# Transformer layer: gated FFN, sparse and dilated attention mixer, gated FFN

A Trainium2 kernel in Tile, and a series of changes to it. Each change is traced through the code, then its result is given.

`run` computes a gated FFN, an attention mixer and a second gated FFN; FP32 operands are split into high and low F32R parts, and `mm3` multiplies them in three matmuls on PE. `opening` starts the first FFN before its norm is known: it multiplies gain-scaled but unnormalised x, `opened["x"]`, while the row factors are computed. In the first call of `ffn`, blocks below `SCALED` multiply their banks by `opened["row"]`, and the calls of `step` write the normalised `opened["scaled"]`, which later blocks read. SBUF slots are shared by tags with fixed counts, in `SLOTS` or at the call that makes the tile, and PSUM banks rotate through `PS_TAGS`. The scheduler orders accesses by tile dependencies, and `opening` fixes the order of Activation, DVE and PE in a manual schedule.

## The inputs

The reference program's inputs, by name, type and shape:

~~~text
x: float32 [1, 512, 1024]
ffn1_pre: float32 [1, 1024]
ffn1_post: float32 [1, 1024]
ffn1_w_gate: float32 [1, 1024, 2816]
ffn1_w_up: float32 [1, 1024, 2816]
ffn1_w_down: float32 [1, 2816, 1024]
mix_pre: float32 [1, 1024]
mix_post: float32 [1, 1024]
w_in: float32 [1, 1024, 5656]
nsa_pe_k: float32 [1, 32, 64]
nsa_w_ck1: float32 [1, 2048, 256]
nsa_w_ck2: float32 [1, 256, 64]
nsa_pe_v: float32 [1, 32, 64]
nsa_w_cv1: float32 [1, 2048, 256]
nsa_w_cv2: float32 [1, 256, 64]
w_nsa_o: float32 [1, 512, 1024]
w_dil_o: float32 [1, 256, 1024]
w_mix_out: float32 [1, 1024, 1024]
ffn2_pre: float32 [1, 1024]
ffn2_post: float32 [1, 1024]
ffn2_w_gate: float32 [1, 1024, 2816]
ffn2_w_up: float32 [1, 1024, 2816]
ffn2_w_down: float32 [1, 2816, 1024]
~~~

## The kernel

This version passes the check below. Parts that the changes do not touch are left out, as marked.

~~~python
from contextlib import ExitStack
import concourse.bass as bass
import concourse.tile as tile
from concourse import mybir
from concourse.masks import make_identity
F32 = mybir.dt.float32
F32R = mybir.dt.float32r
BF16 = mybir.dt.bfloat16
I32 = mybir.dt.int32
AF = mybir.ActivationFunctionType
OP = mybir.AluOpType
AX = mybir.AxisListType
PSUM = bass.MemoryType.PSUM
P = 128
D = 1024
S = 512
KT = D // P
NT = S // P
DFF = 2816
NF = DFF // P
MIX_TAIL = 8
BUSY = 12
OPEN, SCALED = 2, 6
GATES_AHEAD = 4
LAG = 2
EPS = 1e-6
NCMP = 31
FILL = 1e36
FLOOR = 1e32
C_Q, C_KC, C_VC, C_KS, C_VS, C_KW, C_VW, C_G = 0, 512, 640, 768, 896, 1024, 1152, 1280
C_QD, C_KD, C_VD, C_GA = 1304, 2072, 2840, 3608
SLOTS = dict(x=8, Q=4, KA=4, KB=4, V=4, CP=4, W=2, SP=11, PT=8, of=2, ring=3, CB=1)
ACT_TAGS = dict(E=["Q"] * 4 + ["KA"] * 4 + ["KB"] * 4 + ["x"] * 8 + ["of"] * 2, X=["SP"] * 11,
                O=["PT"] * 8 + ["W"] * 2 + ["CB"], Y=["CP"] * 4 + ["V"] * 2)
SPLIT_TAGS = dict(X=["Q"] * 4 + ["KA"] * 2, O=["V"] * 2 + ["KA"] * 2 + ["KB"] * 4 + ["SP"] * 11 + ["PT"] * 3,
                  Y=["PT"] * 5 + ["W"] * 2 + ["CB"] + ["Q"] * 4)
HOLD_TAGS = ["W"] * 2 + ["Q"] * 4 + ["KA"] * 2 + ["V"] * 2 + ["CB", "ring"]
PS_BUFS = dict(S=3, T=2, V=1, F=2)
PS_TAGS = [t for t in PS_BUFS for _ in range(PS_BUFS[t])]
AFTER_FFN, AFTER_MIX = ("SS", "FF", "SS", "TT"), ("SS", "TT", "FF", "SV")
class Layer:
    def __init__(self, ctx, tc, a):
        self.tc, self.nc, self.a = tc, tc.nc, a
        self.pool = ctx.enter_context(tc.tile_pool(name="sb", bufs=1))
        self.psum = ctx.enter_context(tc.tile_pool(name="ps", bufs=1, space=PSUM))
        self.nps = 0
        self.consts()
    def slot(self, tag, dt=F32, shape=(P, S)):
        return self.pool.tile(list(shape), dt, name=tag + "_s", tag=tag, bufs=SLOTS[tag])
    def sbt(self, tag, shape, dt=F32, bufs=1):
        return self.pool.tile(list(shape), dt, name=tag + "_t", tag=tag, bufs=bufs)
    def bank(self, tag=None):
        if tag is None:
            tag = PS_TAGS[self.nps % 8]
            self.nps += 1
        return self.psum.tile([P, S], F32, name="pb_" + tag, tag="p" + tag, bufs=PS_BUFS[tag])
    def consts(self):
        nc, a = self.nc, self.a
        self.ident = self.sbt("ident", [P, P])
        make_identity(nc, self.ident)
        self.mhalf = self.sbt("mhalf", [P, 1])
        nc.vector.memset(self.mhalf, -0.5)
    def raw(self, src, shape):
        r = self.pool.tile([P] + list(shape), F32, name="raw", tag="raw", bufs=3)
        self.nc.sync.dma_start(r, src)
        return r
    def wpair(self, shape):
        n = 1
        for s in shape:
            n *= s
        out = []
        for tag in ("whi", "wlo"):
            w = self.pool.tile([P, 1024], F32R, name=tag, tag=tag, bufs=3)[:, :n]
            if len(shape) == 2:
                w = w.rearrange("p (a b) -> p a b", b=shape[1])
            out.append(w)
        return out
    def split(self, dsthi, dstlo, src):
        self.last_cast = self.nc.scalar.copy(dsthi, src).ins
        self.nc.vector.tensor_sub(dstlo, src, dsthi.bitcast(F32))
    def wslots(self, src, tag):
        out = [], []
        for h in range(2):
            w = [self.slot(tag, F32R).rearrange("p (k f) -> p k f", k=4) for _ in range(2)]
            self.split(w[0], w[1], src[:, 4 * h:4 * h + 4])
            for o, v in zip(out, w):
                o.extend(v[:, k] for k in range(4))
        return out
    def ktiles(self, w):
        return [[v[:, k] for k in range(KT)] for v in w]
    def wsplit(self, src, shape):
        hi, lo = self.wpair(shape)
        self.split(hi, lo, src)
        return hi, lo
    def mm3(self, out, lhi, llo, rhi, rlo, start, stop, skip=False):
        mm = self.nc.tensor.matmul
        mm(out, lhi, rhi, start=start, stop=False, skip_group_check=skip)
        mm(out, lhi, rlo, start=False, stop=False, skip_group_check=skip)
        mm(out, llo, rhi, start=False, stop=stop, skip_group_check=skip)
    def meansq(self, src, n, f=1.0, junk=None):
        if junk is None:
            junk = self.sbt("junk", [P, S], BF16)
        s = self.sbt("ss", [P, 1], bufs=8)
        self.nc.scalar.activation(junk[:, :n], src, AF.Square, scale=f * D ** -0.5, accum_out=s)
        return s
    def rstd(self, parts, f=1.0):
        nc = self.nc
        eps = f * f * EPS
        v = self.sbt("rs", [P, 1], bufs=4)
        if len(parts) == 2:
            nc.vector.tensor_scalar(v, parts[0], parts[1], eps, op0=OP.add, op1=OP.add)
        else:
            nc.vector.tensor_scalar(v, parts[0], eps, None, op0=OP.add)
        r = self.sbt("rs2", [P, 1], bufs=4)
        nc.gpsimd.tensor_tensor(out=r, in0=v, in1=self.mhalf, op=OP.pow)
        return r
    def gains(self, vecs):
        out = []
        for v in vecs:
            gs = [self.slot("CP") for _ in range(2)] if v is not None else None
            for h in range(2 if gs else 0):
                self.nc.sync.dma_start(gs[h], v[h * S:(h + 1) * S].partition_broadcast(P))
            out.append(gs)
        return out
    def row_spread(self, v, tags):
        nc = self.nc
        ones = self.sbt("ones", [1, P])
        nc.vector.memset(ones, 1.0)
        out = []
        for h in range(2):
            row = self.slot("SP")[0:1]
            nc.scalar.dma_start(row, v[h * S:(h + 1) * S].unsqueeze(0))
            b = self.bank(tags[h])
            nc.tensor.matmul(b, ones, row, start=True, stop=True)
            out.append(b)
        return out
    def new_xT(self):
        self.xht = self.sbt("xh", [P, KT, S], F32R)
        self.xlt = self.sbt("xl", [P, KT, S], F32R)
        self.xh = [self.xht[:, k] for k in range(KT)]
        self.xl = [self.xlt[:, k] for k in range(KT)]
    def squares(self, t):
        return [self.meansq(x, S) for x in self.x[2 * t:2 * t + 2]]
    def norm_steps(self, t, pre, tags):
        nc = self.nc
        xn = self.sbt("tmp", [P, D], bufs=2)
        c = slice(t * P, (t + 1) * P)
        xh, xl = self.xht, self.xlt
        pt = {}
        def scale(h, r):
            hc = slice(h * S, (h + 1) * S)
            nc.vector.scalar_tensor_tensor(xn[:, hc], self.x[2 * t + h], r, pre[h], op0=OP.mult, op1=OP.mult)
        def transpose(h):
            pt[h] = self.bank(tags[h])
            for j in range(4):
                nc.tensor.transpose(pt[h][:, j * P:(j + 1) * P], xn[:, (4 * h + j) * P:(4 * h + j + 1) * P], self.ident)
        def cast(h):
            self.last_cast = nc.scalar.copy(xh[:, 4 * h:4 * h + 4, c], pt[h].rearrange("p (j c) -> p j c", j=4)).ins
        def rest(h):
            ks = slice(4 * h, 4 * h + 4)
            nc.vector.tensor_sub(xl[:, ks, c], pt[h].rearrange("p (j c) -> p j c", j=4), xh[:, ks, c].bitcast(F32))
        return scale, transpose, cast, rest
    def norm_T(self, t, pre, tags, sq=None):
        r = self.rstd(sq or self.squares(t))
        scale, transpose, cast, rest = self.norm_steps(t, pre, tags)
        for h in range(2):
            scale(h, r)
        def transposes():
            for h in range(2):
                transpose(h)
                cast(h)
                rest(h)
        return transposes
    def down(self, acts, wload, nk, tail, tags, post, finish):
# ... lines 175 to 178 left out
        for d in range(2):
            banks = [self.bank(tag) for tag in ("STFV", "STFS")[d]]
            held = []
            def mm(t, k, w):
                c = slice(t * P, (t + 1) * P)
                hi, lo = acts[k]
                self.mm3(banks[t], hi[:, c], lo[:, c], w[0], w[1], k == 0, k == nk - 1)
            for k0 in range(0, nk, 2):
                src = wload(d, k0)
                if d == 1 and k0 >= nk - tail:
                    for j in range(2):
                        w = [self.slot(tags.pop(0), F32R) for _ in range(2)]
                        self.split(w[0], w[1], src[:, j])
                        held.append((k0 + j, w))
                else:
                    hi, lo = self.wsplit(src, [2, S])
                    for j in range(2):
                        for t in range(NT):
                            mm(t, k0 + j, (hi[:, j], lo[:, j]))
            if d == 0:
                gain = post()
                for t in range(NT):
                    ms0.append(self.meansq(banks[t], S))
                    nc.vector.tensor_mul(banks[t], banks[t], gain[0][0])
                    y0.append(banks[t])
                continue
            for t in range(NT):
                for k, w in held:
                    mm(t, k, w)
                if t in (1, 2) and self.pending:
                    self.pending.pop(0)()
                r = self.rstd([ms0[t], self.meansq(banks[t], S)])
                y1 = self.slot("ring")
                nc.vector.tensor_mul(y1, banks[t], gain[0][1])
                for x, y in ((self.x[2 * t], y0[t]), (self.x[2 * t + 1], y1)):
                    nc.vector.scalar_tensor_tensor(x, y, r, x, op0=OP.mult, op1=OP.add)
                finish(t, gain[1])
    def ffn(self, wg, wu, wd, post, finish, xsrc, aside=None, opened=None):
        nc = self.nc
        raws = {}
        first = {}
        def unit(n, f, slots=False):
            w = {"g": wg, "u": wu}[n]
            if f % 2 == 0 and not (opened and f == OPEN):
                raws[n] = self.raw(w[:, f * P:(f + 2) * P].rearrange("(k p) f -> p k f", p=P), [KT, 2 * P])
            src = raws[n][:, :, (f % 2) * P:(f % 2 + 1) * P]
            if slots:
                return self.wslots(src, "SP")
            return self.ktiles(self.wsplit(src, [KT, P]))
        def mms(w, b, lo, hi):
            c = slice(lo, hi)
            for k in range(KT):
                self.mm3(b[:, c], w[0][k], w[1][k], self.xh[k][:, c], self.xl[k][:, c], k == 0, k == KT - 1)
        def weight_sums(p):
            r = self.raw(wd[2 * p * P:(2 * p + 2) * P].rearrange("(e p) d -> p e d", p=P), [2, D])
            b11, b12, b21, b22 = r[:, 0, 0:S], r[:, 0, S:D], r[:, 1, 0:S], r[:, 1, S:D]
            t3 = self.sbt("tmp", [P, D], bufs=2)[:, 0:S]
            nc.vector.tensor_sub(t3, b22, b12)
            nc.vector.tensor_sub(b12, b12, b11)
            nc.vector.tensor_sub(b22, b22, b12)
            nc.vector.tensor_sub(b21, b21, b22)
            nc.sync.dma_start(self.tdram[p][:, 3], t3)
            nc.sync.dma_start(self.tdram[p][:, 0:3], r.rearrange("p e d -> p (e d)")[:, S:4 * S])
        todo = [(n, f) for f in range(NF) for n in "gu"]
        if opened:
            first = opened["first"]
            raws = opened["raws"]
            self.xh, self.xl = opened["x"]
        for tag, (n, f) in zip("" if opened else "TTFS", todo):
            w = unit(n, f, len(first) == 3)
            b = self.bank(tag)
            first[n, f] = w, b
            mms(w, b, 0, 2 * P)
            if len(first) in (2, 3) and self.pending:
                self.pending.pop(0)()
        self.nps = 0 if opened else 7
        tags = {n: list(v) for n, v in ACT_TAGS.items()}
        E, O, X, Y = [], [], [], []
        for f in range(NF):
            p, odd = divmod(f, 2)
            if f == 8 and aside:
                aside()
            if opened and f == SCALED:
                self.xh, self.xl = opened["scaled"]
            bs = []
            for n in "gu":
                if (n, f) in first:
                    w, b = first[n, f]
                    if not opened:
                        mms(w, b, 2 * P, S)
                else:
                    w = unit(n, f)
                    b = self.bank()
                    mms(w, b, 0, S)
                    if opened and f < SCALED:
                        opened["step"]()
                bs.append(b)
            act = self.slot(tags["O"].pop(0)) if odd else self.slot("ring")
            if opened and f < SCALED:
                nc.vector.tensor_mul(act, bs[0], opened["row"])
                nc.scalar.activation(act, act, AF.Silu)
                nc.vector.tensor_mul(bs[1], bs[1], opened["row"])
            else:
                nc.scalar.activation(act, bs[0], AF.Silu)
            nc.vector.tensor_mul(act, act, bs[1])
            if not odd:
                ev = act
                weight_sums(p)
                continue
            O.append(act)
            x = self.slot(tags["X"].pop(0))
            if p % 2 == 0:
                y = self.slot(tags["Y"].pop(0))
                Y.append(y)
            h = slice(0, 256), slice(256, 512)
            nc.vector.tensor_add(x[:, h[0]], ev[:, h[1]], act[:, h[1]])
            nc.vector.tensor_sub(x[:, h[1]], ev[:, h[0]], ev[:, h[1]])
            nc.vector.tensor_sub(ev[:, h[1]], x[:, h[0]], ev[:, h[0]])
            nc.vector.tensor_sub(y[:, h[p % 2]], act[:, h[0]], ev[:, h[1]])
            X.append(x)
            hi, lo = [self.slot(tags["E"].pop(0), F32R) for _ in range(2)]
            self.split(hi, lo, ev)
            E.append((hi, lo))
        self.ffn_down(E, O, X, Y, wd, post, finish, xsrc)
    def ffn_down(self, E, O, X, Y, wd, post, finish, xsrc):
        nc = self.nc
        NP = NF // 2
# ... lines 306 to 309 left out
        for i, nm in enumerate(("T1", "T4", "T2", "T3")):
            weights[nm] = lambda a, n, i=i: self.tdram[a:a + n, :, i].rearrange("a p d -> p a d")
        xh = self.sbt("xh", [P, KT, S], F32R)
        xl = self.sbt("xl", [P, KT, S], F32R)
        parts = {"X": [], "O": [], "Y": []}
        def split_next(nm):
            src = {"X": X, "O": O, "Y": Y}[nm]
            i = len(parts[nm])
            if i == len(src):
                return
            if nm == "X" and i < KT:
                hi, lo = xh[:, i], xl[:, i]
            else:
                hi, lo = [self.slot(tags[nm].pop(0), F32R) for _ in range(2)]
            c = slice(0, 256) if nm == "Y" and i == len(src) - 1 else slice(0, S)
            self.split(hi[:, c], lo[:, c], src[i][:, c])
            parts[nm].append((hi, lo))
        def product(a, wname, banks, start, stop, side=None, tail=0, keep=None, between=None):
            held = []
            def mm(t, k, w):
                hi, lo = a(k, t)
                self.mm3(banks[t], hi, lo, w[0], w[1], start and k == 0, stop and k == NP - 1, True)
            for k0 in range(0, NP, 4):
                n = min(4, NP - k0)
                r = self.raw(weights[wname](k0, n), [n, S])
                for k1 in range(0, n, 2):
                    m = min(2, n - k1)
                    if keep and k0 + k1 + m > NP - tail:
                        for j in range(m):
                            w = [self.slot(keep.pop(0), F32R) for _ in range(2)]
                            self.split(w[0], w[1], r[:, k1 + j])
                            held.append((k0 + k1 + j, w))
                        continue
                    hi, lo = self.wsplit(r[:, k1:k1 + m], [m, S])
                    for j in range(m):
                        k = k0 + k1 + j
                        if k >= NP - tail:
                            held.append((k, (hi[:, j], lo[:, j])))
                        else:
                            for t in range(2):
                                mm(t, k, (hi[:, j], lo[:, j]))
                        if side:
                            side(k)
            for t in range(2):
                for k, w in held:
                    mm(t, k, w)
                if t == 0 and between:
                    between()
        def half(lst, off):
            return lambda k, t: [v[:, off + t * P:off + (t + 1) * P] for v in lst[k]]
        def quarter(k, t):
            o = (k % 2) * 256 + t * P
            return [v[:, o:o + P] for v in parts["Y"][k // 2]]
        a = [self.bank("F") for _ in range(2)]
        product(half(E, 0), "B11", a, True, False, lambda k: k % 2 == 0 and split_next("X"))
        u2 = [self.slot("ring") for _ in range(2)]
        for t in range(2):
# ... lines 367 to 371 left out
        c = [self.bank("T") for _ in range(2)]
        product(half(parts["X"], 256), "T3", c, True, False, lambda k: k % 2 == 0 and split_next("O"))
        c22 = [self.slot("of") for _ in range(2)]
        for t in range(2):
# ... lines 376 to 386 left out
        ms = {}
        def scaled(t, h, y):
            ms[t, h] = self.meansq(y, S, 2.0)
            nc.vector.tensor_mul(y, y, gain[0][h])
        def update(t, ys, r=None):
            if r is None:
                r = self.rstd([ms[t, 0], ms[t, 1]], 2.0)
            for h in range(2):
                x = self.x[2 * t + h]
                nc.vector.scalar_tensor_tensor(x, ys[h], r, x, op0=OP.mult, op1=OP.add)
        for t in range(2):
            scaled(t, 0, a[t])
        for t in range(2):
            scaled(2 + t, 1, c22[t])
        product(quarter, "B22", d, False, True, None, 4, None, lambda: scaled(0, 1, d[0]))
        scaled(1, 1, d[1])
        for t in range(2):
            update(t, (a[t], d[t]))
        for t in range(2):
            finish(t, gain[1])
        def between():
            scaled(2, 0, c[0])
            while self.pending:
                self.pending.pop(0)()
        product(half(parts["O"], 256), "T4", c, False, True, None, 6, list(HOLD_TAGS), between)
        update(2, (c[0], c22[0]))
# ... lines 413 to 417 left out
    def wcols(self, segs):
        w = self.a["w_in"][0]
        n = sum(s[1] for s in segs)
        r = self.pool.tile([P, KT, n], F32, name="raw", tag="raw", bufs=3)
        o = 0
        for c, m in segs:
            self.nc.sync.dma_start(r[:, :, o:o + m], w[:, c:c + m].rearrange("(k p) f -> p k f", p=P))
            o += m
        return r
    def proj_T(self, src, bank=None, part=None, w=None):
        if w is None:
            w = [[v[:, k] for k in range(KT)] for v in self.wsplit(src, [KT, P])]
        if bank is None:
            bank = self.bank("F")
        c = slice(*(part or (0, S)))
        for k in range(KT):
            self.mm3(bank[:, c], w[0][k], w[1][k], self.xh[k][:, c], self.xl[k][:, c], k == 0, k == KT - 1)
        return bank, w
    def k_parts(self, b, perm):
# ... lines 437 to 448 left out
    def q_parts(self, b, perm):
        nc = self.nc
        q0, q1 = self.slot("Q", F32R), self.slot("Q", F32R)
        nc.scalar.mul(q0[0:64], perm(b[0:64]), 0.125)
        nc.scalar.mul(q1[64:128], perm(b[64:128]), 0.125)
        nc.vector.scalar_tensor_tensor(q0[64:128], perm(b[0:64]), 0.125, q0[0:64].bitcast(F32), op0=OP.mult, op1=OP.subtract)
        nc.vector.scalar_tensor_tensor(q1[0:64], perm(b[64:128]), 0.125, q1[64:128].bitcast(F32), op0=OP.mult, op1=OP.subtract)
        return q0, q1
    def scores(self, out, q, ka, kb, half, qc, kc):
        mm = self.nc.tensor.matmul
        mm(out, q[:, qc], ka[:, kc], start=True, stop=False)
        mm(out, q[:, qc], kb[half][:, kc], start=False, stop=True)
    def softmax_rows(self, p, s, w, st_m, st_d):
        nc = self.nc
        nc.vector.tensor_tensor_reduce(p, s, w, -1.0, FLOOR, OP.add, OP.min, st_m)
        nc.scalar.activation(p, p, AF.Exp, bias=st_m, scale=-1.0, accum_out=st_d)
    def distances(self):
# ... lines 466 to 478 left out
    def positions(self):
        nc = self.nc
        pe = self.slot("SP")
        nc.sync.dma_start(pe[0:16, 0:P], self.a["nsa_pe_k"][0].rearrange("(j r) d -> j (r d)", r=2))
        nc.sync.dma_start(pe[16:32, 0:P], self.a["nsa_pe_v"][0].rearrange("(j r) d -> j (r d)", r=2))
        b = self.bank("T")
        nc.tensor.transpose(b[:, 0:32], pe[0:32, 0:P], self.ident[0:32, 0:32])
        self.pe = self.sbt("pe", [P, 2, 16])
        nc.vector.tensor_copy(self.pe, b[:, 0:32].rearrange("p (a j) -> p a j", a=2))
    def block_rows(self, b):
        nc = self.nc
        kc = [self.slot("SP") for _ in range(2)]
        for g in range(2):
            rows = b[64 * g:64 * g + 64]
            nc.scalar.copy(kc[g][0:64], rows)
            nc.vector.tensor_copy(kc[g][64:128, 0:S - 1], rows[:, 1:S])
        return kc
# ... lines 496 to 511 left out
    def w_cmp(self, which):
        return self.a["nsa_w_ck1" if which == 0 else "nsa_w_cv1"][0].rearrange("(j p) n -> p j n", p=P)
    def hidden_early(self, which):
        r = self.raw(self.w_cmp(which)[:, 0:8], [8, 256])
        out = []
        for i in range(0, 8, 2):
            hi, lo = [self.slot("x", F32R).rearrange("p (j n) -> p j n", j=2) for _ in range(2)]
            self.split(hi, lo, r[:, i:i + 2])
            out.extend((hi[:, j], lo[:, j]) for j in range(2))
        return out
# ... lines 522 to 536 left out
    def gelu(self):
        nc = self.nc
        m = 2 * NCMP
        x, u1 = self.slot("SP")[0:m], self.slot("SP")[0:m]
        nc.scalar.copy(x, self.hid[64:64 + m])
        nc.vector.tensor_add(x, self.hid[0:m], x)
        nc.scalar.activation(u1, x, AF.Square)
        nc.vector.tensor_scalar(u1, u1, 0.044715, 1.0, op0=OP.mult, op1=OP.add)
        nc.vector.tensor_mul(u1, u1, x)
        nc.scalar.activation(u1, u1, AF.Tanh, scale=0.7978845608028654)
        nc.vector.scalar_tensor_tensor(u1, u1, 1.0, x, op0=OP.add, op1=OP.mult)
        return u1
# ... lines 549 to 585 left out
    def v_weights(self, n=280):
        nc = self.nc
        ws = []
        w = self.a["w_in"][0].rearrange("(k p) f -> p k f", p=P)
        for k0, nk in ((0, 3), (3, 3), (6, 2)):
            r = self.pool.tile([P, nk, n], F32, name="raw", tag="raw", bufs=3)
            o = 0
            for c, m in ((C_VS, P), (C_VW, P), (C_G, 24)):
                nc.sync.dma_start(r[:, :, o:o + m], w[:, k0:k0 + nk, c:c + m])
                o += m
            ws.append(self.wsplit(r, [nk, n]))
        return ws
# ... lines 598 to 615 left out
    def gated(self, d, n, g):
        nc = self.nc
        nc.vector.tensor_scalar(d, d, 1e-30, None, op0=OP.max)
        nc.vector.reciprocal(d, d)
        nc.vector.tensor_mul(d, d, g)
# ... lines 621 to 651 left out
    PLACE = {3: (0, 0), 2: (1, 0), 0: (1, 384), 1: (2, 0)}
    TPLACE = {0: (0, 0), 1: (1, 0), 3: (1, 384), 2: (2, 0)}
# ... lines 654 to 695 left out
    def hb_values(self, probs, br, half, out, first):
        for kk in range(NT):
            v = self.vn[kk][:, 2 * br + half].rearrange("p h d -> p (h d)")
            for pi, pp in enumerate(probs[kk]):
                self.nc.tensor.matmul(out[:, kk * P:S], v, pp, start=first and kk == 0 and pi == 0, stop=False,
                                      skip_group_check=True)
    def fold(self, dst, half, top, bot):
        nc = self.nc
        rows = slice(64 * half, 64 * half + 64)
        far, near = (bot, top) if half == 0 else (top, bot)
        nc.scalar.copy(dst[rows], far)
        nc.vector.tensor_add(dst[rows], near, dst[rows])
# ... lines 708 to 779 left out
    def merge_unit(self, u):
        if u % 2 == 0:
            self.mraw = self.wcols([(C_GA + u * P, 2 * P)])
        b, _ = self.proj_T(self.mraw[:, :, (u % 2) * P:(u % 2 + 1) * P])
        s = self.slot("ring")
        self.nc.scalar.copy(s, b)
        self.nc.sync.dma_start(self.gdram[u], s)
    def dil(self, fillers):
# ... lines 788 to 820 left out
        def attend(g, j, q, kb, ka):
            st = stats[g]
            for half in range(2):
# ... lines 824 to 850 left out
                probs[g].append(rows)
            if j == 1 and g:
                nc.sync.dma_start(self.sdram[g - 1].rearrange("(n r) c -> n r c", r=4), st.rearrange("p t h s -> p t (h s)"))
        prev = None
        for g in range(3):
            for j in range(2):
                cur = (g, j) + project(g, j)
                if prev is not None:
                    attend(*prev)
                    fillers()
# ... lines 861 to 867 left out
        mn = self.sbt("mn", [P, NT, 4])
        nc.vector.tensor_tensor(mn, nat[0][:, :, :, 0], nat[1][:, :, :, 0], op=OP.min)
        nc.vector.tensor_tensor(mn, mn, nat[2][:, :, :, 0], op=OP.min)
        fac = [self.sbt(f"fac{g}", [P, NT, 4]) for g in range(3)]
        z = self.sbt("z", [P, NT, 4])
        zt = self.sbt("zt", [P, NT, 4])
        for g in range(3):
            nc.vector.tensor_sub(fac[g], mn, nat[g][:, :, :, 0])
            self.last_exp = nc.scalar.activation(fac[g], fac[g], AF.Exp).ins
            dst_ = z if g == 0 else zt
            nc.vector.scalar_tensor_tensor(dst_, nat[g][:, :, :, 1], 1e-30, fac[g], op0=OP.max, op1=OP.mult)
            if g:
# ... lines 880 to 882 left out
        for g in range(3):
            nc.vector.tensor_mul(fac[g], fac[g], z)
            if g == 0:
                gf.append(fac[0])
            else:
                nc.sync.dma_start(self.fdram[g - 1].rearrange("(t p) c -> p t c", p=P), fac[g])
                f = self.sbt(f"gf{g}", [P, NT, 4])
# ... lines 890 to 893 left out
        def keep(b, g, t):
            v = self.slot(vtags[4 * g + t], F32R).rearrange("p (n h d) -> p n h d", n=4, h=2)
            src = b.rearrange("p (n d) -> p n d", n=4)
            nc.scalar.copy(v[:, :, 0], src)
            nc.vector.tensor_sub(v[:, :, 1], src, v[:, :, 0].bitcast(F32))
            return v
        r = self.wcols([(C_VD, 256)])
        ws = [self.wsplit(r[:, 4 * u:4 * u + 4], [4, 256]) for u in range(2)]
        vt.append([])
        for t in range(NT):
            b = self.bank("F")
            c = slice(t * P, (t + 1) * P)
            for k in range(KT):
                w = ws[k // 4]
                self.mm3(b[:, 0:256], self.xh[k][:, c], self.xl[k][:, c], w[0][:, k % 4], w[1][:, k % 4], k == 0, k == KT - 1)
            vt[0].append(keep(b[:, 0:256], 0, t))
        fillers()
        banks = [self.bank(tag) for tag in "SSTT"]
        wv = self.a["w_in"][0][:, C_VD + 256:C_VD + 768]
        for k0 in range(0, KT, 2):
            if k0 % 4 == 0:
                r = self.raw(wv[k0 * P:(k0 + 4) * P].rearrange("(k p) f -> p k f", p=P), [4, S])
            w = self.wsplit(r[:, k0 % 4:k0 % 4 + 2], [2, S])
            for j in range(2):
                xs = [x[k0 + j].rearrange("p (n r) -> p r n", r=4) for x in (self.xh, self.xl)]
                for t in range(NT):
                    self.mm3(banks[t], xs[0][:, t], xs[1][:, t], w[0][:, j], w[1][:, j], k0 + j == 0, k0 + j == KT - 1)
        for g in (1, 2):
            vt.append([keep(banks[t][:, 256 * g - 256:256 * g], g, t) for t in range(NT)])
            fillers()
        def value(g, t, hh):
            return vt[g][t][:, hh].rearrange("p h d -> p (h d)")
        def transposed(g, hh):
# ... lines 927 to 939 left out
            for kbs in ((0, 2), (1, 3)):
                b = self.bank("T")
                o, places = 0, []
                for kk in kbs:
                    qts = [t for t in (kk, kk + 1) if t < NT]
                    for n, t in enumerate(qts):
                        blk = pr[t][:, P:2 * P] if t == kk and t > 0 else pr[t][:, 0:P]
                        nc.tensor.transpose(b[:, o + n * P:o + (n + 1) * P], blk, self.ident)
                    places.append((kk, slice(kk * P, (kk + len(qts)) * P), slice(o, o + len(qts) * P)))
                    o += len(qts) * P
                hi, lo = self.slot("PT", F32R), self.slot("PT", F32R)
                self.split(hi[:, 0:o], lo[:, 0:o], b[:, 0:o])
# ... lines 952 to 973 left out
        pend = {}
        for n in range(len(items) + 1):
            if n < len(items):
                hh, g = items[n]
                pend[n] = transposed(g, hh)
# ... lines 979 to 981 left out
            if g == 0:
                acc = self.slot("ring")
            values(g, hh, pend.pop(n - 1), acc)
            if g < 2:
                continue
# ... lines 987 to 991 left out
            if half == 1:
                hi, lo = [self.slot("W" if j == 0 else "CP", F32R) for _ in range(2)]
                self.split(hi, lo, of)
                self.dh.append(hi)
                self.dl.append(lo)
    def mixer(self, post, finish):
# ... lines 998 to 1003 left out
        def fill(n):
            def f():
                for _ in range(n):
                    u = next(units, None)
                    if u is not None:
                        self.merge_unit(u)
            return f
        count = [0]
        def fill_half():
            count[0] += 1
            if count[0] % 3 == 2:
                fill(1)()
# ... lines 1016 to 1023 left out
        def load_gates(d):
            if d < KT:
                gates.append([self.slot("KB" if d < 2 else "SP") for _ in range(2)])
                for g, u in zip(gates[d], (d, 8 + d)):
                    nc.sync.dma_start(g, self.gdram[u])
        for d in range(GATES_AHEAD):
            load_gates(d)
        for d in range(KT):
            if d % 2 == 0:
                r = self.pool.tile([P, 4, 256], F32, name="raw", tag="raw", bufs=3)
                for h in range(2):
                    nc.sync.dma_start(r[64 * h:64 * h + 64], wn[h][:, :, d * P:(d + 2) * P])
                w = self.wsplit(r, [4, 256])
                if d % 4 == 0:
                    rd = self.raw(wd[:, :, d * P:(d + 4) * P], [2, 512])
                    w_d = self.wsplit(rd, [2, 512])
            b1, b2 = self.bank(), self.bank()
            c = slice((d % 2) * P, (d % 2 + 1) * P)
            for k in range(4):
                self.mm3(b1, w[0][:, k, c], w[1][:, k, c], self.oh[k], self.ol[k], k == 0, k == 3)
            c = slice((d % 4) * P, (d % 4 + 1) * P)
            for k in range(2):
                self.mm3(b2, w_d[0][:, k, c], w_d[1][:, k, c], self.dh[k], self.dl[k], k == 0, k == 1)
            load_gates(d + GATES_AHEAD)
            g1, g2 = gates[d]
# ... lines 1049 to 1058 left out
        def wload(d, k0):
            if k0 % 4 == 0:
                raw["r"] = self.raw(wm[k0 * P:(k0 + 4) * P, d * S:(d + 1) * S].rearrange("(a p) d -> p a d", p=P), [4, S])
            return raw["r"][:, k0 % 4:k0 % 4 + 2]
        self.load_x(self.xdram)
        self.down(ys, wload, KT, MIX_TAIL, ["SP"] * 11 + ["CB"] + ["KB"] * 4, post, finish)
    def load_x(self, src):
        self.x = []
        for t in range(NT):
            for h in range(2):
                x = self.slot("x")
                self.nc.sync.dma_start(x, src[t * P:(t + 1) * P, h * S:(h + 1) * S])
                self.x.append(x)
    def opening(self, wg, wu):
        nc, a = self.nc, self.a
        ET = mybir.EngineType
        xt = [self.slot("x") for _ in range(KT)]
        raw = [self.pool.tile([P, 4, S], F32, name="raw", tag="raw", bufs=3) for _ in range(2)]
        gcol = self.sbt("gcol", [P, KT])
        xh = [self.slot("SP", F32R) for _ in range(KT)]
        xl = [self.slot(t, F32R) for t in ["KA"] * 4 + ["KB"] * 4]
        def lw(eng, k, n):
            eng.dma_start(raw[k // 4][:, k % 4:k % 4 + n], a["w0"][k * P:(k + n) * P].rearrange("(n p) f -> p n f", p=P))
        nc.scalar.dma_start(gcol, a["g0"])
        lw(nc.scalar, 0, 1)
        for k in range(KT):
            nc.sync.dma_start(xt[k], a["xt"][k * P:(k + 1) * P])
            if k in (0, 1, 3, 5):
                lw(nc.sync, k + 1, 2 if k else 1)
        xn = []
        for t in range(2):
            xn.append(self.sbt("tmp", [P, D], bufs=2))
            nc.sync.dma_start(xn[t], a["x"][0][t * P:(t + 1) * P])
        raws = {"g": self.raw(wg[:, OPEN * P:(OPEN + 2) * P].rearrange("(k p) f -> p k f", p=P), [KT, 2 * P])}
        for t in range(2, NT):
            xn.append(self.sbt("tmp", [P, D], bufs=2))
            nc.sync.dma_start(xn[t], a["x"][0][t * P:(t + 1) * P])
        raws["u"] = self.raw(wu[:, OPEN * P:(OPEN + 2) * P].rearrange("(k p) f -> p k f", p=P), [KT, 2 * P])
        ones = self.sbt("onesq", [P, P])
        nc.gpsimd.memset(ones, 1.0)
        banks = [self.bank(t) for t in "TTFSF"]
        rowb = self.bank("V")
        ss = self.sbt("ssum", [P, NT])
        rs = self.sbt("srt", [P, NT])
        with self.tc.manual_schedule(engines={ET.Activation, ET.DVE, ET.PE}):
            for i in range(BUSY):
                nc.tensor.transpose(rowb[:, (i % 4) * P:(i % 4 + 1) * P], self.ident, self.ident)
            w = None
            for k in range(KT):
                if k % 2 == 0:
                    w = [v.rearrange("p (j f) -> p j f", j=2) for v in self.wpair([2 * S])]
                hi, lo = [v[:, k % 2] for v in w]
                src = raw[k // 4][:, k % 4]
                g = gcol[:, k:k + 1]
                if k == 0:
                    nc.vector.tensor_copy(hi, src)
                nc.scalar.mul(xh[k], xt[k], g)
                if k:
                    nc.scalar.copy(hi, src)
                nc.vector.scalar_tensor_tensor(xl[k], xt[k], g, xh[k].bitcast(F32), op0=OP.mult, op1=OP.subtract)
                nc.vector.tensor_sub(lo, src, hi.bitcast(F32))
                for i, (l, r) in enumerate(((hi, xh[k]), (hi, xl[k]), (lo, xh[k]))):
                    for b in range(4):
                        c = slice((b // 2 + 2 * (b % 2)) * P, (b // 2 + 2 * (b % 2) + 1) * P)
                        nc.tensor.matmul(banks[b], l[:, c], r, start=k == 0 and i == 0, stop=k == KT - 1 and i == 2)
            for t in range(NT):
                if t == 2:
                    w = self.ktiles(self.wsplit(raws["g"][:, :, 0:P], [KT, P]))
                nc.scalar.activation(xn[t], xn[t], AF.Square, scale=D ** -0.5, accum_out=ss[:, t:t + 1])
            nc.vector.tensor_scalar(ss, ss, EPS, None, op0=OP.add)
            nc.gpsimd.tensor_tensor(out=rs, in0=ss, in1=self.mhalf.to_broadcast([P, NT]), op=OP.pow)
            diag = self.slot("V")
            for t in range(NT):
                nc.vector.tensor_scalar(diag[:, t * P:(t + 1) * P], self.ident, rs[:, t:t + 1], None, op0=OP.mult)
            for k in range(KT):
                self.mm3(banks[4], w[0][k], w[1][k], xh[k], xl[k], k == 0, k == KT - 1)
            nc.tensor.matmul(rowb, ones, diag, start=True, stop=True)
            row = self.slot("V")
            nc.scalar.copy(row, rowb)
        self.new_xT()
        scaled = self.xh, self.xl
        left = list(range(KT))
        def step():
            for k in [left.pop(0) for _ in range(min(1 + (len(left) == KT), len(left)))]:
                nc.vector.scalar_tensor_tensor(xt[k], xt[k], gcol[:, k:k + 1], row, op0=OP.mult, op1=OP.mult)
                self.split(scaled[0][k], scaled[1][k], xt[k])
        todo = [(n, f) for f in range(3) for n in "gu"]
        self.pending = []
        return dict(raws=raws, first={nf: (None, b) for nf, b in zip(todo, banks)}, x=(xh, xl), row=row, step=step,
                    scaled=scaled)
    def run(self, out):
        nc, a = self.nc, self.a
        self.xdram = self.tc.dram_tile([S, D], F32, name="xdram")
        self.x2dram = self.tc.dram_tile([S, D], F32, name="x2dram")
        self.tdram = self.tc.dram_tile([NF // 2, P, 4, S], F32, name="tdram")
        opened = self.opening(a["ffn1_w_gate"][0], a["ffn1_w_up"][0])
        def boundary(post, pre, store, tags=None):
            def load():
                return self.gains((post, pre))
            def finish(t, gain):
                if store is not None:
                    for h in range(2):
                        nc.sync.dma_start(store[t * P:(t + 1) * P, h * S:(h + 1) * S], self.x[2 * t + h])
                if pre is not None:
                    if t == 0:
                        self.new_xT()
                    self.pending.append(self.norm_T(t, gain, tags[t]))
            return load, finish
        self.ffn(a["ffn1_w_gate"][0], a["ffn1_w_up"][0], a["ffn1_w_down"][0],
                 *boundary(a["ffn1_post"][0], a["mix_pre"][0], self.xdram, AFTER_FFN), a["x"][0], self.distances, opened)
        self.mixer(*boundary(a["mix_post"][0], a["ffn2_pre"][0], self.x2dram, AFTER_MIX))
        self.ffn(a["ffn2_w_gate"][0], a["ffn2_w_up"][0], a["ffn2_w_down"][0],
                 *boundary(a["ffn2_post"][0], None, out), self.x2dram)
_INS = ['x', 'ffn1_pre', 'ffn1_post', 'ffn1_w_gate', 'ffn1_w_up', 'ffn1_w_down',
        'mix_pre', 'mix_post', 'w_in', 'nsa_pe_k', 'nsa_w_ck1', 'nsa_w_ck2',
        'nsa_pe_v', 'nsa_w_cv1', 'nsa_w_cv2', 'w_nsa_o', 'w_dil_o', 'w_mix_out',
        'ffn2_pre', 'ffn2_post', 'ffn2_w_gate', 'ffn2_w_up', 'ffn2_w_down', 'xt', 'g0', 'w0']
def build(tc, *aps):
    with ExitStack() as ctx:
        layer = Layer(ctx, tc, dict(zip(_INS, aps)))
        layer.run(aps[len(_INS)][0])
def kernel(**inputs):
    import numpy as np
# ... lines 1182 to 1189 left out
    for name in _INS:
        a = np.ascontiguousarray(inputs[name])
        arrays[f"in_{name}_dram"] = a
        args.append(nc.dram_tensor(f"in_{name}_dram", a.shape, mybir.dt.from_np(a.dtype), kind="ExternalInput").ap())
    args.append(nc.dram_tensor("out_0_dram", (1, S, D), F32, kind="ExternalOutput").ap())
# ... lines 1195 to 1199 left out
~~~

## The check

Each version is built for the chip and then run in the instruction-level simulator with its race detector on. The run must end, and the outputs must be finite and agree with the reference within bounds. A version can fail by a data race (a PSUM bank conflict among them), a semaphore race, a deadlock, NaN or inf, wrong values, a read of memory that it has not written, or a refusal by the build. The simulator fills memory that was never written with NaN and refuses most reads of bytes that still belong to an earlier tile. Tile gives a tile its slot at its first write; tiles of one tag take their slots in the order in which the code first writes them, while other ready work may be reordered; a deadlock over slots is found when the kernel is built.

## Change 1, to the kernel above

~~~diff
--- before.py
+++ after.py
@@ -1122,14 +1122,13 @@
                         c = slice((b // 2 + 2 * (b % 2)) * P, (b // 2 + 2 * (b % 2) + 1) * P)
                         nc.tensor.matmul(banks[b], l[:, c], r, start=k == 0 and i == 0, stop=k == KT - 1 and i == 2)
             for t in range(NT):
-                if t == 2:
-                    w = self.ktiles(self.wsplit(raws["g"][:, :, 0:P], [KT, P]))
                 nc.scalar.activation(xn[t], xn[t], AF.Square, scale=D ** -0.5, accum_out=ss[:, t:t + 1])
             nc.vector.tensor_scalar(ss, ss, EPS, None, op0=OP.add)
             nc.gpsimd.tensor_tensor(out=rs, in0=ss, in1=self.mhalf.to_broadcast([P, NT]), op=OP.pow)
             diag = self.slot("V")
             for t in range(NT):
                 nc.vector.tensor_scalar(diag[:, t * P:(t + 1) * P], self.ident, rs[:, t:t + 1], None, op0=OP.mult)
+            w = self.ktiles(self.wsplit(raws["g"][:, :, 0:P], [KT, P]))
             for k in range(KT):
                 self.mm3(banks[4], w[0][k], w[1][k], xh[k], xl[k], k == 0, k == KT - 1)
             nc.tensor.matmul(rowb, ones, diag, start=True, stop=True)
~~~

Inside the manual schedule of `opening`, the change moves the `wsplit` of `raws["g"]` from the loop of squares to just before the matmuls into `banks[4]`. Two things are to be checked: whether the in-order streams of Activation, DVE and PE still reach this split without a circular wait over `whi` and `wlo` slots, and whether `w` names the completed split of `raws["g"]` when `mm3` reads it.

`whi` and `wlo` have three slots each. The `k` loop takes four pairs, at `k` 0, 2, 4 and 6, so this split is the fifth and reuses the slots of the pair for `k` 2 and 3. The readers of that pair are a `tensor_sub` and matmuls of the `k` loop, ahead on DVE and PE. On Activation the copy into `whi` now follows four squares, and on DVE the `tensor_sub` follows the `diag` writes. `tmp` has two slots, so the loads of `xn[2]` and `xn[3]` wait for squares 0 and 1. `raws["g"]` has the third of three `raw` slots and is loaded before `xn[2]`. `diag` waits for `rs`, which waits for the squares. Every wait in the three streams is for work of an earlier line of the schedule, or for a load that itself waits at most for such work, so no circle forms.

Between the `k` loop and the new line, the squares, `ss`, `rs` and `diag` do not name `w`. The new line binds `w` to eight views each of `whi` and `wlo`, and the matmuls into `banks[4]` follow directly. Each waits for the copy and `tensor_sub` that wrote its view, so they read the completed split.

Verdict: it passes the check.

Result: the version passed the check.

## Change 2, to the kernel above

~~~diff
--- before.py
+++ after.py
@@ -251,7 +251,7 @@
             mms(w, b, 0, 2 * P)
             if len(first) in (2, 3) and self.pending:
                 self.pending.pop(0)()
-        self.nps = 0 if opened else 7
+        self.nps = 7
         tags = {n: list(v) for n, v in ACT_TAGS.items()}
         E, O, X, Y = [], [], [], []
         for f in range(NF):
~~~

The change starts the PSUM rotation `self.nps` at 7 in both calls of `ffn`, where the call with `opened` started it at 0. Two things are to be checked: whether each bank the rotation takes after `opening` has its previous holder's last read earlier in the code, and whether the shifted tags of `b1` and `b2` in `mixer` still find banks that come free.

`opening` holds banks T, T, F, S, F for g and u of blocks 0 and 1 and g of block 2, and V for `rowb`. From 7 the rotation gives u of block 2 an F, blocks 3 to 5 S, S, S, T, T, V, and block 6 F, F. The first F was g of block 1, last read there by `nc.vector.tensor_mul(act, bs[0], opened["row"])`. Two S slots are free; the third was u of block 1. The T slots were block 0's, V was read by `nc.scalar.copy(row, rowb)`, and block 6's F slots were block 2's. Afterwards a slot returns after eight requests, four blocks later, and each block reads both its banks before the next. All these reads come earlier in the code.

In `mixer`, `b1` and `b2` take two consecutive entries per turn of `d`, now one place back in the ring. Eight entries name S, T, V, F exactly 3, 2, 1, 2 times, as in `PS_BUFS`. No pair exceeds a tag's slots, and a bank returns after four turns wherever the ring starts. The `F` banks of `merge_unit` are emptied by `self.nc.scalar.copy(s, b)`.

Verdict: it passes the check.

Result: the version passed the check.

## Change 3, on top of change 2

~~~diff
--- before.py
+++ after.py
@@ -219,7 +219,9 @@
         first = {}
         def unit(n, f, slots=False):
             w = {"g": wg, "u": wu}[n]
-            if f % 2 == 0 and not (opened and f == OPEN):
+            if opened and f == OPEN and n in opened["raws"]:
+                raws[n] = opened["raws"].pop(n)
+            elif f % 2 == 0:
                 raws[n] = self.raw(w[:, f * P:(f + 2) * P].rearrange("(k p) f -> p k f", p=P), [KT, 2 * P])
             src = raws[n][:, :, (f % 2) * P:(f % 2 + 1) * P]
             if slots:
@@ -242,7 +244,6 @@
         todo = [(n, f) for f in range(NF) for n in "gu"]
         if opened:
             first = opened["first"]
-            raws = opened["raws"]
             self.xh, self.xl = opened["x"]
         for tag, (n, f) in zip("" if opened else "TTFS", todo):
             w = unit(n, f, len(first) == 3)
@@ -256,10 +257,8 @@
         E, O, X, Y = [], [], [], []
         for f in range(NF):
             p, odd = divmod(f, 2)
-            if f == 8 and aside:
+            if f == 2 and aside:
                 aside()
-            if opened and f == SCALED:
-                self.xh, self.xl = opened["scaled"]
             bs = []
             for n in "gu":
                 if (n, f) in first:
@@ -1096,7 +1095,7 @@
         raws["u"] = self.raw(wu[:, OPEN * P:(OPEN + 2) * P].rearrange("(k p) f -> p k f", p=P), [KT, 2 * P])
         ones = self.sbt("onesq", [P, P])
         nc.gpsimd.memset(ones, 1.0)
-        banks = [self.bank(t) for t in "TTFSF"]
+        banks = [self.bank(t) for t in "TTFS"]
         rowb = self.bank("V")
         ss = self.sbt("ssum", [P, NT])
         rs = self.sbt("srt", [P, NT])
@@ -1122,16 +1121,12 @@
                         c = slice((b // 2 + 2 * (b % 2)) * P, (b // 2 + 2 * (b % 2) + 1) * P)
                         nc.tensor.matmul(banks[b], l[:, c], r, start=k == 0 and i == 0, stop=k == KT - 1 and i == 2)
             for t in range(NT):
-                if t == 2:
-                    w = self.ktiles(self.wsplit(raws["g"][:, :, 0:P], [KT, P]))
                 nc.scalar.activation(xn[t], xn[t], AF.Square, scale=D ** -0.5, accum_out=ss[:, t:t + 1])
             nc.vector.tensor_scalar(ss, ss, EPS, None, op0=OP.add)
             nc.gpsimd.tensor_tensor(out=rs, in0=ss, in1=self.mhalf.to_broadcast([P, NT]), op=OP.pow)
             diag = self.slot("V")
             for t in range(NT):
                 nc.vector.tensor_scalar(diag[:, t * P:(t + 1) * P], self.ident, rs[:, t:t + 1], None, op0=OP.mult)
-            for k in range(KT):
-                self.mm3(banks[4], w[0][k], w[1][k], xh[k], xl[k], k == 0, k == KT - 1)
             nc.tensor.matmul(rowb, ones, diag, start=True, stop=True)
             row = self.slot("V")
             nc.scalar.copy(row, rowb)
@@ -1139,10 +1134,11 @@
         scaled = self.xh, self.xl
         left = list(range(KT))
         def step():
-            for k in [left.pop(0) for _ in range(min(1 + (len(left) == KT), len(left)))]:
+            if left:
+                k = left.pop(0)
                 nc.vector.scalar_tensor_tensor(xt[k], xt[k], gcol[:, k:k + 1], row, op0=OP.mult, op1=OP.mult)
                 self.split(scaled[0][k], scaled[1][k], xt[k])
-        todo = [(n, f) for f in range(3) for n in "gu"]
+        todo = [(n, f) for f in range(2) for n in "gu"]
         self.pending = []
         return dict(raws=raws, first={nf: (None, b) for nf, b in zip(todo, banks)}, x=(xh, xl), row=row, step=step,
                     scaled=scaled)
~~~

The change computes unit g of block 2 in `ffn` instead of `opening`, lets `step` handle one `k`, runs `aside` at block 2 and drops the switch to `opened["scaled"]`. Two things are to be checked: whether blocks from `SCALED` on, which skip `opened["row"]`, multiply scaled x, and whether the `SP`, `KA` and `KB` slots held by `opened["x"]` come free for the tiles of `ACT_TAGS`.

With the `SCALED` lines deleted, `self.xh, self.xl` stay at `opened["x"]` for all 22 blocks. Those tiles lack the row factor, and from block 6 the `else` branch applies `AF.Silu` without `opened["row"]`. Blocks 6 to 21 would therefore give wrong values, but that shows only in a run, and the build comes first.

`opened["x"]` holds eight of eleven `SP` slots and all four of `KA` and of `KB`; its last readers are the matmuls of block 21. `ACT_TAGS["E"]` gives four `Q`, then `KA`, then `KB`. The splits of `ev` from blocks 4 and 6 wait for `KA`, that of block 8 for `KB`, and each `ev` keeps one of three `ring` slots.

Block 10 gets no `ring` tile, so its banks stay unread, and blocks 12 and 14 queue behind it. Odd blocks continue in `PT`. Blocks 10 and 14 hold both F banks, block 12 both T. Both units of block 16 and u of block 17 wait for banks, holding all three `whi` slots. Block 18 cannot split weights, block 21 never runs, and `KA` never comes free.

Verdict: it deadlocks.

Result: the version deadlocked.

~~~text
DeadlockException: Deadlock detected!
Tile KA_s_658 (needed by I-660, InstTensorCopy from kernel.py::79) is waiting for a slot of tag 'KA' of pool 'sb' (bufs=4); all of that tag's slots are held by KA_s_92, KA_s_93, KA_s_94, KA_s_95.
Tile KB_s_947 (needed by I-949, InstTensorCopy from kernel.py::79) is waiting for a slot of tag 'KB' of pool 'sb' (bufs=4); all of that tag's slots are held by KB_s_96, KB_s_97, KB_s_98, KB_s_99.
Tile ring_s_1013 (needed by I-1014, InstActivation from kernel.py::281) is waiting for a slot of tag 'ring' of pool 'sb' (bufs=3); all of that tag's slots are held by ring_s_569, ring_s_724, ring_s_868.
Tile pb_T_1390 (needed by I-1391, InstMatmult from kernel.py::97) is waiting for a slot of tag 'pT' of pool 'ps' (bufs=2); all of that tag's slots are held by pb_T_1101, pb_T_1132.
[cut]
~~~

## Change 4, on top of change 1

~~~diff
--- before.py
+++ after.py
@@ -1138,7 +1138,8 @@
         scaled = self.xh, self.xl
         left = list(range(KT))
         def step():
-            for k in [left.pop(0) for _ in range(min(1 + (len(left) == KT), len(left)))]:
+            if left:
+                k = left.pop(0)
                 nc.vector.scalar_tensor_tensor(xt[k], xt[k], gcol[:, k:k + 1], row, op0=OP.mult, op1=OP.mult)
                 self.split(scaled[0][k], scaled[1][k], xt[k])
         todo = [(n, f) for f in range(3) for n in "gu"]
~~~

The change makes each call of `step` scale and split one `k` of `xt`, where the first call took two. Two things are to be checked: whether the calls of `step` before block `SCALED` number enough to write all `KT` parts of `opened["scaled"]`, and whether `row`, `gcol` and `xt` keep their slots until the last `step` that reads them.

`banks` has five entries, from `"TTFSF"`, so `first` holds g and u of blocks 0 and 1 and g of block 2. `opened["step"]()` is called for units outside `first` with `f < SCALED`: u of block 2 and both units of blocks 3, 4 and 5, which is 1 + 6 = 7 calls. `left` starts with `KT` = 8 entries and each call now pops one. Parts 0 to 6 of `opened["scaled"]` are written, and 7 stays in `left`.

At block 6 `self.xh` becomes the `xh` tile of `new_xT`, whose parts the `step` calls fill. The matmuls of unit g run `k` from 0 to 7, and the first of `mm3` at `k` = 7 reads `self.xh[7]`, which is unwritten. Nothing in the code gives it a value, so the sums could not be right.

`row` is last read in block 5, and `gcol` has its own tile. The `x` tags in `ACT_TAGS["E"]` begin with the seventh pair, in block 13, long after the last `step`. The slots hold, so the missing eighth part alone breaks the kernel.

Verdict: it reads memory that it has not written, or goes out of bounds.

Result: the version read memory that it had not written, or went out of bounds.

~~~text
RuntimeError: Attempt to read data for sbuf tensor xh_t_329 (id: 56) accessed memory that's uninitialized
~~~

## Change 5, on top of change 2

~~~diff
--- before.py
+++ after.py
@@ -219,7 +219,9 @@
         first = {}
         def unit(n, f, slots=False):
             w = {"g": wg, "u": wu}[n]
-            if f % 2 == 0 and not (opened and f == OPEN):
+            if opened and f == OPEN and n in opened["raws"]:
+                raws[n] = opened["raws"].pop(n)
+            elif f % 2 == 0:
                 raws[n] = self.raw(w[:, f * P:(f + 2) * P].rearrange("(k p) f -> p k f", p=P), [KT, 2 * P])
             src = raws[n][:, :, (f % 2) * P:(f % 2 + 1) * P]
             if slots:
@@ -242,7 +244,6 @@
         todo = [(n, f) for f in range(NF) for n in "gu"]
         if opened:
             first = opened["first"]
-            raws = opened["raws"]
             self.xh, self.xl = opened["x"]
         for tag, (n, f) in zip("" if opened else "TTFS", todo):
             w = unit(n, f, len(first) == 3)
@@ -1096,7 +1097,7 @@
         raws["u"] = self.raw(wu[:, OPEN * P:(OPEN + 2) * P].rearrange("(k p) f -> p k f", p=P), [KT, 2 * P])
         ones = self.sbt("onesq", [P, P])
         nc.gpsimd.memset(ones, 1.0)
-        banks = [self.bank(t) for t in "TTFSF"]
+        banks = [self.bank(t) for t in "TTFS"]
         rowb = self.bank("V")
         ss = self.sbt("ssum", [P, NT])
         rs = self.sbt("srt", [P, NT])
@@ -1122,16 +1123,12 @@
                         c = slice((b // 2 + 2 * (b % 2)) * P, (b // 2 + 2 * (b % 2) + 1) * P)
                         nc.tensor.matmul(banks[b], l[:, c], r, start=k == 0 and i == 0, stop=k == KT - 1 and i == 2)
             for t in range(NT):
-                if t == 2:
-                    w = self.ktiles(self.wsplit(raws["g"][:, :, 0:P], [KT, P]))
                 nc.scalar.activation(xn[t], xn[t], AF.Square, scale=D ** -0.5, accum_out=ss[:, t:t + 1])
             nc.vector.tensor_scalar(ss, ss, EPS, None, op0=OP.add)
             nc.gpsimd.tensor_tensor(out=rs, in0=ss, in1=self.mhalf.to_broadcast([P, NT]), op=OP.pow)
             diag = self.slot("V")
             for t in range(NT):
                 nc.vector.tensor_scalar(diag[:, t * P:(t + 1) * P], self.ident, rs[:, t:t + 1], None, op0=OP.mult)
-            for k in range(KT):
-                self.mm3(banks[4], w[0][k], w[1][k], xh[k], xl[k], k == 0, k == KT - 1)
             nc.tensor.matmul(rowb, ones, diag, start=True, stop=True)
             row = self.slot("V")
             nc.scalar.copy(row, rowb)
@@ -1139,10 +1136,11 @@
         scaled = self.xh, self.xl
         left = list(range(KT))
         def step():
-            for k in [left.pop(0) for _ in range(min(1 + (len(left) == KT), len(left)))]:
+            if left:
+                k = left.pop(0)
                 nc.vector.scalar_tensor_tensor(xt[k], xt[k], gcol[:, k:k + 1], row, op0=OP.mult, op1=OP.mult)
                 self.split(scaled[0][k], scaled[1][k], xt[k])
-        todo = [(n, f) for f in range(3) for n in "gu"]
+        todo = [(n, f) for f in range(2) for n in "gu"]
         self.pending = []
         return dict(raws=raws, first={nf: (None, b) for nf, b in zip(todo, banks)}, x=(xh, xl), row=row, step=step,
                     scaled=scaled)
~~~

The change computes unit g of block 2 in `ffn` instead of `opening`, passes the preloaded weights by popping `opened["raws"]`, and lets `step` handle one `k` per call. Two things are to be checked: whether each preloaded `raw` tile is taken once and keeps its slot through block 3, and whether the calls of `step` before `SCALED` write all `KT` parts of `opened["scaled"]`.

`opened["raws"]` holds two tiles, g and u, each with the columns of blocks 2 and 3. In `unit`, `f == OPEN` with `n in opened["raws"]` pops one tile for g and one for u into the local `raws`. At block 3 neither branch applies, so the second half of the same tile is read, and block 4 loads anew. The second `ffn` has `opened` as None and loads at every even block. `raw` has three slots: g takes the third, and u takes that of `raw[0]`, last read at `k` = 3. A slot stays held until the last reader of its tile, here the splits of block 3, and later `raw` tiles wait for it or for another. Those splits are earlier in the code than block 4's loads, so each tile is taken once and kept.

`banks` now has four entries, so `first` covers blocks 0 and 1 only. The units outside it below `SCALED` are g and u of blocks 2, 3, 4 and 5, giving eight calls of `step`. Each pops one of `KT` = 8 entries, so all eight parts are written before block 6 reads `opened["scaled"]`. The rotation, from 7, now gives block 2 F, S, block 3 S, S, block 4 T, T and block 5 V, F, each a free bank or one whose last read is earlier in the code.

Verdict: it passes the check.

Result: the version passed the check.

## Change 6, to the kernel above

~~~diff
--- before.py
+++ after.py
@@ -1130,6 +1130,7 @@
             diag = self.slot("V")
             for t in range(NT):
                 nc.vector.tensor_scalar(diag[:, t * P:(t + 1) * P], self.ident, rs[:, t:t + 1], None, op0=OP.mult)
+            w = self.ktiles(self.wsplit(raws["g"][:, :, 0:P], [KT, P]))
             for k in range(KT):
                 self.mm3(banks[4], w[0][k], w[1][k], xh[k], xl[k], k == 0, k == KT - 1)
             nc.tensor.matmul(rowb, ones, diag, start=True, stop=True)
@@ -1139,7 +1140,8 @@
         scaled = self.xh, self.xl
         left = list(range(KT))
         def step():
-            for k in [left.pop(0) for _ in range(min(1 + (len(left) == KT), len(left)))]:
+            if left:
+                k = left.pop(0)
                 nc.vector.scalar_tensor_tensor(xt[k], xt[k], gcol[:, k:k + 1], row, op0=OP.mult, op1=OP.mult)
                 self.split(scaled[0][k], scaled[1][k], xt[k])
         todo = [(n, f) for f in range(3) for n in "gu"]
~~~

The change adds a second `wsplit` of `raws["g"]` before the matmuls into `banks[4]`, keeping the first, and makes each `step` handle one `k`. Two things are to be checked: whether the second pair finds `whi` and `wlo` slots in the manual schedule although nothing reads the first pair, and whether the calls of `step` before `SCALED` write all `KT` parts of `opened["scaled"]`.

The `k` loop takes four pairs from three slots each of `whi` and `wlo`; the fourth reuses the slots of `k` 0 and 1. The split at `t == 2` is the fifth pair, in the slots of `k` 2 and 3, and the added split is the sixth, in those of `k` 4 and 5. For these slots both wait for readers in the `k` loop, ahead on DVE and PE. The unread fifth pair is finished with its own copy and `tensor_sub`, and the sixth does not need its slots. `mm3` uses the `w` bound last, so the first place holds.

`first` has five entries: g and u of blocks 0 and 1, and g of block 2. The branch that calls `opened["step"]()` is reached below `SCALED` by u of block 2 and by two units in each of blocks 3, 4 and 5, seven in all. With one pop per call, `left` still contains 7 afterwards. Block 6 sets `self.xh` to `opened["scaled"][0]`, and `mms` for unit g reaches `k` = 7. Its first matmul reads part 7 of the `xh` tile, which the eighth `step` would have written, so it reads unwritten memory.

Verdict: it reads memory that it has not written, or goes out of bounds.

Result: the version read memory that it had not written, or went out of bounds.

~~~text
RuntimeError: Attempt to read data for sbuf tensor xh_t_333 (id: 58) accessed memory that's uninitialized
~~~
